# A change to a kernel

A Trainium2 kernel in raw Bass. Each change is traced through the code before it is run; then its result is given, and at the end why.

## The inputs

From the reference program:

~~~python
D_MODEL = 1024
BATCH = 1
SEQ = 1024
DEPTH = 1
PLE_DIM = 256
D_POOL = D_MODEL // 2
POOL_WINDOWS = (2, 4, 8, 16)
N_POOL_GROUPS = len(POOL_WINDOWS)
POOL_GROUP_DIM = D_POOL // N_POOL_GROUPS
SB_HEADS = 8
SB_HEAD_DIM = 64
D_SB = SB_HEADS * SB_HEAD_DIM
Q_BLOCK = 128
D_FF = ((8 * D_MODEL // 3 + 255) // 256) * 256
D_IN = D_POOL + 3 * D_SB + 2 * D_MODEL
RMS_EPS = 1e-6
A_HEADS = 8
A_HEAD_DIM = 64
A_WIDTH = A_HEADS * A_HEAD_DIM
DECAY_LORA = 64
ICLR_LORA = 64
DECAY_SCALE = 0.6065306597
GN_EPS = 64e-5
B_HEADS = 8
QK_NOPE_DIM = 64
QK_ROPE_DIM = 32
V_HEAD_DIM = 64
Q_LORA_RANK = 256
KV_LORA_RANK = 128
B_WIDTH = B_HEADS * V_HEAD_DIM
ROPE_THETA = 10000.0
NORM_EPS = 1e-6
N_BRANCHES = 2
SHIFT_COLS = 3 * A_WIDTH + DECAY_LORA + ICLR_LORA
IN_COLS = SHIFT_COLS + A_WIDTH + Q_LORA_RANK + KV_LORA_RANK + QK_ROPE_DIM + B_WIDTH + N_BRANCHES * D_MODEL
_drawn_inputs = setup_inputs
def setup_inputs(seed=0):
    out = dict(first_inputs(seed))
    for name, value in second_inputs(seed + 1).items():
        if name != "x":
            out[name + "_2"] = value
    return out
def setup_inputs(seed=0):
    import zlib
    import numpy as np
    out = dict(_drawn_inputs(seed))
    spreads = {}
    factors = {'pool_scale': 3.754,
     'norm_ple': 8.0,
     'b_gate_2': 8.0,
     'k_k_2': 48.2,
     'gn_bias_2': 57.728,
     'g_q_2': 8.0,
     'g_kv_2': 7.702,
     'w0_2': 3.371,
     'w_decay_up_2': 6.325,
     'w_iclr_up_2': 2.88,
     'k_a_2': 8.0,
     'gn_gain_2': 8.0}
    for name, (base, spread) in spreads.items():
        noise = np.random.default_rng([zlib.crc32(name.encode()), seed]).standard_normal(out[name].shape)
        drawn = base * np.exp(spread * noise) if base else spread * noise
        out[name] = __import__('jax').numpy.asarray(drawn.astype(out[name].dtype))
    for name, factor in factors.items():
        out[name] = (out[name] * factor).astype(out[name].dtype)
    return out
~~~

## The kernel

This version passes the check below. Parts that the changes do not touch are left out, as marked.

~~~python
from contextlib import ExitStack
import numpy as np
import concourse.bass as bass
from concourse import mybir
F32 = mybir.dt.float32
F32R = mybir.dt.float32r
I32 = mybir.dt.int32
ACT = mybir.ActivationFunctionType
ALU = mybir.AluOpType
AX = mybir.AxisListType
P = 128
D = 1024
S = 1024
# ... lines 14 to 20 stand in the diff
PAIRS = 4
HD = 64
FF = 2816
FF_TILES = FF // P
FF_CHUNKS = (8, 8, 6)
assert sum(FF_CHUNKS) == FF_TILES
GN_EPS = 64e-5
DECAY = 0.6065306597
CH = 64
NC = HALF // CH
LEVELS = 5
ROPE = 32
ROPE_THETA = 10000.0
MLA_SCALE = (HD + ROPE) ** -0.5
ROUND = 1.5 * 2.0 ** 23
TWO_PI = (6.28125, 1.93500518798828125e-3, 3.0199159819e-07)
PI_BELOW = 3.1415925
CONST = {}
_at = 0
for _name, _width in (("ident", P), ("mean", P), ("headsum", P),
                      ("sb_mask", P), ("mla_mask", P), ("pair_ident", HD), ("strict_t", HD), ("strict", HD),
                      ("incl_t", HD), ("lev0", HD), ("lev0_t", HD), ("lev1", HD), ("lev2", HD), ("lev3", HD),
                      ("lev4", HD), ("lev5", HD), ("rope_sum", P), ("pool_count", 64), ("reset", HALF),
                      ("rope", 8)):
    CONST[_name] = (_at, _at + _width)
    _at += _width
N_CONST = _at
VEC = {}
_at = 0
for _name, _width in (("norm_mix", 8), ("norm_ffn", 8), ("norm_ple", 8), ("norm_final", 8), ("pool_scale", 4),
                      ("g_pre", 8), ("g_post", 8), ("b_gate", 16), ("mu", 13), ("w0", 4), ("a0", 4), ("k_k", 4),
                      ("k_a", 4), ("r_k", 4), ("gn_gain", 4), ("gn_bias", 4), ("g_q", 2), ("g_kv", 1)):
    VEC[_name] = _at
    _at += _width
N_VEC = _at
BLK = {"pool": 0}
TILE = {"pool": 0}
def _stage(name, after, blocks, tiles):
    BLK[name] = BLK[after] + blocks
    TILE[name] = TILE[after] + tiles
_stage("sb", "pool", 4, 4)
_stage("merge", "sb", 16, 16)
_stage("out", "merge", 24, 32)
_stage("ffn", "out", 8, 8)
_stage("ple", "ffn", 2 * FF_TILES + KT * len(FF_CHUNKS), 2 * FF_TILES + KT * len(FF_CHUNKS))
_stage("mla", "ple", 16, 16)
_stage("rwkv", "mla", 4 + 2 * 4, 4 + 5 * 4)
_stage("merge2", "rwkv", 2 + 4 * 8, 2 + 10 * 4)
_stage("out2", "merge2", 8, 16)
_stage("end", "out2", 8, 8)
class Core:
    def __init__(self, nc, ctx):
        self.nc, self.ctx, self.sems = nc, ctx, {}
        self.ahead, self.half = {}, {}
    def sem(self, name):
        if name not in self.sems:
            self.sems[name] = self.ctx.enter_context(self.nc.semaphore(name))
        return self.sems[name]
    def at(self, name, offset, shape, dt=F32):
        return self.nc.alloc_sbuf_tensor_at(name, [P, *shape], dt, offset=offset)
def layout(nc, ctx):
    k = Core(nc, ctx)
    kb = 1024
    W = 16512
    K = W + 24 * kb
    H = K + 10 * kb
# ... lines 87 to 92 left out
    k.const = k.at("const", K, [N_CONST])
    k.vec = k.at("vec", V + 12 * kb, [N_VEC])
    k.one = k.at("one", V + 12 * kb + 4 * N_VEC, [1])
    k.h_hi = k.at("h_hi", H, [KT, S], F32R)
    k.h_lo = k.at("h_lo", H + 32 * kb, [KT, S], F32R)
    k.x = k.at("x_res", X, [KT, S])
    k.inv = k.at("inv", V, [S])
    k.tmp0 = k.at("tmp0", V + 4 * kb, [S])
    k.tmp1 = k.at("tmp1", V + 8 * kb, [S])
    k.tmp = [k.tmp0, k.tmp1]
    k.sq = [k.tmp0, k.tmp1]
    k.sq_ple = [k.at(f"sq_ple{n}", C + (24 + 4 * n) * kb, [S]) for n in range(2)]
    k.sumsq = k.at("sumsq", C + 56 * kb, [S])
    k.std = k.at("std", C + 60 * kb, [S])
    k.u_pad = k.at("u_pad", X, [16 + S])
    k.win = [k.at(f"win{n}", X + (n + 1) * 4160, [16 + S]) for n in range(2)]
    k.pooled = k.at("pooled", X + 3 * 4160, [S])
    k.ya_hi = k.at("ya_hi", C, [4, S], F32R)
    k.ya_lo = k.at("ya_lo", C + 16 * kb, [4, S], F32R)
    k.yb_hi = k.at("yb_hi", C + 32 * kb, [4, S], F32R)
    k.yb_lo = k.at("yb_lo", C + 48 * kb, [4, S], F32R)
    k.sb_q = [k.at(f"sb_q{h}", X + 4 * h * kb, [S]) for h in range(2)]
    k.sb_k = k.at("sb_k", X + 8 * kb, [S])
    k.sb_v = k.at("sb_v", X + 12 * kb, [KT, P])
    k.sb_a = k.at("sb_a", X + 16 * kb, [2, S])
    k.sb_f = k.at("sb_f", X + 24 * kb, [2, S])
    k.sb_vt = k.at("sb_vt", V + 4 * kb, [S])
    k.sb_o = k.at("sb_o", V + 4 * kb, [KT, P])
    k.sb_at = k.at("sb_at", V + 8 * kb, [2, HALF])
    k.merged = k.at("merged", X, [KT, S])
    k.x_again = k.at("x_again", C, [KT, S])
    k.hid_hi = k.at("hid_hi", C, [SUB, S], F32R)
    k.hid_lo = k.at("hid_lo", C + 32 * kb, [SUB, S], F32R)
    k.p_raw = k.at("p_raw", C + 16 * kb, [2, S])
    k.p_hi = k.at("p_hi", C, [2, S], F32R)
    k.p_lo = k.at("p_lo", C + 8 * kb, [2, S], F32R)
    k.cq_hi = k.at("cq_hi", X, [2, S], F32R)
    k.cq_lo = k.at("cq_lo", X + 8 * kb, [2, S], F32R)
    k.ckv_hi = k.at("ckv_hi", X + 16 * kb, [1, S], F32R)
    k.ckv_lo = k.at("ckv_lo", X + 20 * kb, [1, S], F32R)
    k.trig = k.at("trig", X + 24 * kb, [S])
    k.inv_q = k.at("inv_q", X + 28 * kb, [S])
    k.inv_kv = k.at("inv_kv", C, [S])
    k.mla_k = k.at("mla_k", C + 4 * kb, [S])
    k.mla_q = k.at("mla_q", C + 8 * kb, [S])
    k.mla_v = k.at("mla_v", C + 12 * kb, [2, KT, HD])
    k.mla_p = k.at("mla_p", C + 16 * kb, [2, S])
    k.mla_o = k.at("mla_o", C + 24 * kb, [KT, P])
    k.mla_gate = k.at("mla_gate", C + 28 * kb, [S])
    k.mla_vt = k.at("mla_vt", V + 4 * kb, [S])
    k.mla_out = k.at("mla_out", C + 32 * kb, [4, S])
    k.mla_pt = k.at("mla_pt", V + 8 * kb, [2, HALF])
    k.latent = k.at("latent", C + 32 * kb, [3, S])
    k.latent_sq = k.at("latent_sq", C + 44 * kb, [3, S])
    k.latent_std = k.at("latent_std", C + 56 * kb, [2, S])
    k.pos = k.at("pos", V + 4 * kb, [S], I32)
    k.angle = k.at("angle", V + 8 * kb, [S])
    k.turns = k.at("turns", X + 16 * kb, [S])
    k.pe_raw = k.at("pe_raw", X + 20 * kb, [S])
# ... lines 152 to 157 stand in the diff
    at = X + 3 * 4128
    k.rw_z = k.at("rw_z", at, [S])
    k.rw_sg = k.at("rw_sg", at + 4 * kb, [S])
    k.rw_b = k.at("rw_b", at + 8 * kb, [S])
    k.rw_kk = k.at("rw_kk", at + 12 * kb, [S])
    k.rw_centred = k.at("rw_centred", at + 16 * kb, [HALF])
    k.rw_s = k.at("rw_s", at + 18 * kb, [HD])
    k.rw_pc = k.at("rw_pc", at + 18 * kb + 256, [S // CH])
    assert at + 18 * kb + 320 <= C
    k.rw_up = k.at("rw_up", K + 4 * N_CONST + 32, [P])
    k.rw_d = k.at("rw_d", V + 4 * kb, [S])
    k.rw_e = k.at("rw_e", V + 8 * kb, [S])
    k.rw_t = [k.at(f"rw_t{n}", V + (4 + 2 * n) * kb, [HALF]) for n in range(3)]
    k.gate_out = k.at("gate_out", V + 4 * kb, [S])
    k.rw_rstd = k.at("rw_rstd", V + 10 * kb, [HALF])
    k.rw_l = k.at("rw_l", C, [S])
    k.rw_wdad = k.at("rw_wdad", C + 4 * kb, [S])
    k.rw_out = k.at("rw_out", C + 8 * kb, [2, HALF])
    at = C + 12 * kb
    for name in ("rp", "kkp", "bq", "kq", "be", "ke", "rkv"):
        k.ahead[name] = [k.at(f"rw_{name}{g}", at + 2 * g * kb, [NC, HD]) for g in range(2)]
        at += 4 * kb
    for name in ("lt", "akt", "xm", "xt", "t1", "arbt", "arkt", "kkp_tm", "v_tm", "be_tm", "ke_tm", "akv"):
        k.half[name] = k.at(f"rw_{name}", at, [NC, HD])
        at += 2 * kb
    assert at <= V
    for name, room in (("w1_t", "lt"), ("u0", "xm"), ("u", "t1"), ("s", "akt"), ("y", "akv")):
        k.half[name] = k.half[room]
    k.back = [k.at(f"back{n}", at, [S]) for n, at in enumerate([X + 4 * n * kb for n in (0, 1, 2, 5, 6)] + [C, C + 4 * kb])]
    k.yb2_hi, k.yb2_lo, k.ya2_hi, k.ya2_lo = (k.at(name, H + 16 * n * kb, [PAIRS, S], F32R)
                                              for n, name in enumerate(("yb2_hi", "yb2_lo", "ya2_hi", "ya2_lo")))
    k.x1_again = k.at("x1_again", C, [KT, S])
    k.dps = nc.alloc_psum_tensor("dps", [P, 2, S], F32)
    k.aps = nc.alloc_psum_tensor("aps", [P, 4, HALF], F32)
    return k
def const(k, name, lo=0, hi=P):
    a, b = CONST[name]
    return k.const[lo:hi, a:b]
def vec(k, name, n):
    return k.vec[:, bass.ds(n + VEC[name], 1)] if not isinstance(n, int) else k.vec[:, VEC[name] + n:VEC[name] + n + 1]
def one(t, n):
    return t[:, n, :] if isinstance(n, int) else t[:, bass.ds(n, 1), :].rearrange("p a t -> p (a t)")
def dense(k, pe, blk, slot, sub, rhs_hi, rhs_lo, n_k, pair, use, done, rows=P, ready=None,
          first=True, last=True):
    pe.wait_ge(k.sem("w_split"), blk + 1)
    if first:
        pe.wait_ge(k.sem(f"pair{pair}_out"), use + 1)
    for t in range(n_k):
        if ready is not None:
            pe.wait_ge(k.sem(ready[0]), ready[1] + t + 1)
        for n, (w, x) in enumerate(((k.w_hi, rhs_hi), (k.w_hi, rhs_lo), (k.w_lo, rhs_hi))):
            for h in range(2):
                mm = k.nc.tensor.matmul(k.dps[0:rows, pair, h * HALF:(h + 1) * HALF], w[:, slot, sub + t, 0:rows],
                                        x(t)[:, h * HALF:(h + 1) * HALF],
                                        start=first and t == 0 and n == 0, stop=last and t == n_k - 1 and n == 2)
    if done is not None:
        mm.then_inc(k.sem(done), 1)
def dense_part(k, pe, blk, slot, pair, use, done, lo, hi):
    if lo == 0:
        pe.wait_ge(k.sem("w_split"), blk + 1)
        pe.wait_ge(k.sem(f"pair{pair}_out"), use + 1)
    for n in range(lo, hi):
        t, h = n // 6, n % 2
        w, x = ((k.w_hi, k.h_hi), (k.w_hi, k.h_lo), (k.w_lo, k.h_hi))[n % 6 // 2]
        mm = k.nc.tensor.matmul(k.dps[:, pair, h * HALF:(h + 1) * HALF], w[:, slot, t, :], x[:, t, h * HALF:(h + 1) * HALF],
                                start=n < 2, stop=n >= 6 * KT - 2, skip_group_check=True)
    if hi == 6 * KT:
        mm.then_inc(k.sem(done), 1)
def stat(k, pe, norm):
    pe.wait_ge(k.sem("sumsq_done"), KT * (norm + 1) + 2)
    for h in range(2):
        mm = k.nc.tensor.matmul(k.aps[:, h, :], const(k, "mean"), k.sumsq[:, h * HALF:(h + 1) * HALF],
                                start=True, stop=True)
    mm.then_inc(k.sem("stat_done"), 1)
def fixed_wait(k, act):
    act.wait_ge(k.sem("vec_loaded"), 16)
def split_act(k, act, n, gain=None, src=None):
    src = k.x if src is None else src
    scale = 1.0 if gain is None else vec(k, gain, n)
    if not isinstance(n, int):
        fixed_wait(k, act)
    k.nc.scalar.activation(one(k.h_hi, n), one(src, n), ACT.Copy, scale=scale).then_inc(k.sem("h_hi_done"), 1)
def split_dve(k, dve, fill, n, gain=None, src=None):
    src = k.x if src is None else src
    dve.wait_ge(k.sem("h_hi_done"), n + (KT * fill + 1))
    if gain is None:
        ins = k.nc.vector.tensor_tensor(one(k.h_lo, n), one(src, n), one(k.h_hi, n).bitcast(F32), ALU.subtract)
    else:
        ins = k.nc.vector.scalar_tensor_tensor(one(k.h_lo, n), one(src, n), vec(k, gain, n),
                                               one(k.h_hi, n).bitcast(F32), ALU.mult, ALU.subtract)
    ins.then_inc(k.sem("h_lo_done"), 1)
def square_wait(k, act, norm, n):
    act.wait_ge(k.sem("sumsq_done"), n + (KT * norm + 1))
def square_act(k, act, norm, n, sq, waited=False):
    if not waited:
        square_wait(k, act, norm, n)
    if not isinstance(n, int) and not waited:
        fixed_wait(k, act)
    k.nc.scalar.activation(sq, one(k.x, n), ACT.Square).then_inc(k.sem("sq_done"), 1)
def sumsq_begin(k, dve, norm):
    if norm:
        dve.wait_ge(k.sem("stat_done"), norm)
    k.nc.vector.memset(k.sumsq[:, :], 0.0).then_inc(k.sem("sumsq_zero"), 1)
    dve.wait_ge(k.sem("sumsq_zero"), norm + 1)
def sumsq_dve(k, dve, norm, n, sq):
    dve.wait_ge(k.sem("sumsq_done"), n + (KT * norm + 2))
    dve.wait_ge(k.sem("sq_done"), n + (KT * norm + 1))
    k.nc.vector.tensor_tensor(k.sumsq[:, :], k.sumsq[:, :], sq, ALU.add).then_inc(k.sem("sumsq_done"), 1)
def inv_act(k, act, norm):
    act.wait_ge(k.sem("stat_done"), norm + 1)
    k.nc.scalar.activation(k.std[:, :], k.aps[:, 0:2, :].rearrange("p a b -> p (a b)"), ACT.Sqrt,
                           bias=EPS).then_inc(k.sem("std_done"), 1)
def inv_dve(k, dve, norm):
    dve.wait_ge(k.sem("std_done"), norm + 1)
    k.nc.vector.reciprocal(k.inv[:, :], k.std[:, :]).then_inc(k.sem("inv_done"), 1)
    dve.wait_ge(k.sem("inv_done"), norm + 1)
def rows(x):
    return lambda t: x[:, t, :]
def entry_act(k, act, x_t):
    for q in range(4):
        act.dma_start(k.x[:, 2 * q:2 * q + 2, :], x_t[:, 2 * q:2 * q + 2, :]).then_inc(k.sem(f"x_loaded{q}"), 16)
    act.wait_ge(k.sem("vec_loaded"), 16)
    for n in range(KT):
        if n % 2 == 0:
            act.wait_ge(k.sem(f"x_loaded{n // 2}"), 16)
# ... lines 283 to 288 stand in the diff
    for n in range(KT):
        split_dve(k, dve, 0, n, "norm_mix")
        sumsq_dve(k, dve, 0, n, k.sq[n % 2][:, :])
    inv_dve(k, dve, 0)
def pool_pe(k, pe):
    for g in range(POOL_GROUPS):
        dense(k, pe, BLK["pool"] + g, g % 2, 0, rows(k.h_hi), rows(k.h_lo), KT, g % 2, g // 2, "blk_done",
              ready=("h_lo_done", 0) if g == 0 else None)
        if g == 0:
            pe.wait_ge(k.sem("const_loaded"), 16)
            stat(k, pe, 0)
def pool_dve(k, dve):
    v = k.nc.vector
    dve.wait_ge(k.sem("const_loaded"), 16)
    v.memset(k.u_pad[:, 0:16], 0.0).then_inc(k.sem("u_zero"), 1)
    sums = 0
    for g, w in enumerate(WINDOWS):
        dve.wait_ge(k.sem("blk_done"), BLK["pool"] + g + 1)
        if g == 0:
            dve.wait_ge(k.sem("inv_done"), 1)
            dve.wait_ge(k.sem("u_zero"), 1)
        v.tensor_tensor(k.u_pad[:, 16:], k.dps[:, g % 2, :], k.inv[:, :], ALU.mult).then_inc(k.sem(f"pair{g % 2}_out"), 1)
        dve.wait_ge(k.sem(f"pair{g % 2}_out"), g // 2 + 2)
        src, reach, step = k.u_pad, 1, 1
        while step < w:
            dst = k.win[0] if src is not k.win[0] else k.win[1]
            v.tensor_tensor(dst[:, reach:], src[:, reach:], src[:, reach - step:16 + S - step],
                            ALU.add).then_inc(k.sem("win_done"), 1)
            sums += 1
            dve.wait_ge(k.sem("win_done"), sums)
            src, step = dst, 2 * step
            reach += step
        if g:
            dve.wait_ge(k.sem("pool_hi_done"), g)
        a = CONST["pool_count"][0] + 16 * g
        v.tensor_tensor(k.pooled[:, 0:16], src[:, 16:32], k.const[:, a:a + 16], ALU.mult).then_inc(k.sem("head_done"), 1)
        v.scalar_tensor_tensor(k.pooled[:, 16:], src[:, 32:], 1.0 / w, k.u_pad[:, 32:], ALU.mult,
                               ALU.subtract).then_inc(k.sem("body_done"), 1)
        dve.wait_ge(k.sem("head_done"), g + 1)
        v.tensor_tensor(k.pooled[:, 0:16], k.pooled[:, 0:16], k.u_pad[:, 16:32], ALU.subtract).then_inc(k.sem("pooled_done"), 1)
        dve.wait_ge(k.sem("pool_hi_done"), g + 1)
        v.tensor_tensor(k.ya_lo[:, g, :], k.pooled[:, :], k.ya_hi[:, g, :].bitcast(F32),
                        ALU.subtract).then_inc(k.sem("pool_lo_done"), 1)
def pool_act(k, act):
    for g in range(POOL_GROUPS):
        act.wait_ge(k.sem("body_done"), g + 1)
        act.wait_ge(k.sem("pooled_done"), g + 1)
        k.nc.scalar.activation(k.ya_hi[:, g, :], k.pooled[:, :], ACT.Copy).then_inc(k.sem("pool_hi_done"), 1)
UNITS = [(0, b) for b in range(KT)] + [(1, b) for b in range(KT - 1, -1, -1)]
N_UNITS = len(UNITS)
TURNS = [(u, first, min(4, b + 1 - first)) for u, (h, b) in enumerate(UNITS) for first in range(0, b + 1, 4)]
N_TURNS = len(TURNS)
UNIT_END = [max(g for g, t in enumerate(TURNS) if t[0] == u) for u in range(N_UNITS)]
HEAD_END = [max(g for g, t in enumerate(TURNS) if UNITS[t[0]][0] == h) for h in range(2)]
def unit_turns(u):
    return [g for g, t in enumerate(TURNS) if t[0] == u]
def sb_z(k, u):
    return k.aps[:, 2 * (u % 2):2 * (u % 2) + 2, :].rearrange("p a b -> p (a b)")
def sb_turned(k, g):
    return k.dps[:, 1 - g % 2, 0:HALF]
def sb_sums(k, h):
    return k.dps[:, 1 - h, HALF:]
# ... lines 351 to 356 stand in the diff
        dense(k, pe, blk + 1, 1, 0, rows(k.h_hi), rows(k.h_lo), KT, 1, use, "blk_done")
        dense(k, pe, blk + 2, 0, 0, rows(k.h_hi), rows(k.h_lo), KT, 0, use + 1, "blk_done")
        def scores(u):
            h, b = UNITS[u]
            if u >= 2:
                pe.wait_ge(k.sem("sb_beta_done"), i * N_UNITS + (u - 1))
            for lo in range(0, (b + 1) * P, HALF):
# ... lines 364 to 370 stand in the diff
            pe.wait_ge(k.sem("sb_a_done"), i * N_UNITS + (u + 1))
            if g >= 2:
                pe.wait_ge(k.sem("sb_at_done"), i * N_TURNS + (g - 1))
            for t in range(n):
                mm = k.nc.tensor.transpose(sb_turned(k, g)[:, t * P:(t + 1) * P], k.sb_a[:, u % 2, (first + t) * P:(first + t + 1) * P], ident)
            mm.then_inc(k.sem("sb_t_done"), 1)
        def values(g):
            u, first, n = TURNS[g]
            h, b = UNITS[u]
            pe.wait_ge(k.sem("sb_at_done"), i * N_TURNS + (g + 1))
            for t in range(n):
                mm = mul(sb_sums(k, h)[:, b * HD:(b + 1) * HD], k.sb_at[:, g % 2, t * P:(t + 1) * P],
                         k.sb_v[:, first + t, h * HD:(h + 1) * HD], start=g in (0, HEAD_END[0] + 1) and t == 0,
                         stop=first + t == b, skip_group_check=True)
            mm.then_inc(k.sem("sb_pv_done"), 1)
        pe.wait_ge(k.sem("pair0_out"), use + 2)
        pe.wait_ge(k.sem("pair1_out"), use + 2)
        pe.wait_ge(k.sem("sb_y_done"), i + 1)
        scores(0)
        pe.wait_ge(k.sem("pair0_out"), use + 3)
        for b in range(KT):
            mm = k.nc.tensor.transpose(k.aps[:, 2 + b // 4, (b % 4) * P:(b % 4 + 1) * P], k.sb_vt[:, b * P:(b + 1) * P], ident)
        mm.then_inc(k.sem("sb_vtr_done"), 1)
        pe.wait_ge(k.sem("sb_v_done"), i + 1)
        scores(1)
        for s in range(2, N_UNITS + 2):
            if s < N_UNITS:
                scores(s)
            for g in unit_turns(s - 2):
                turn(g)
                if g:
                    values(g - 1)
        values(N_TURNS - 1)
        pe.wait_ge(k.sem("pool_lo_done"), POOL_GROUPS)
        pe.wait_ge(k.sem("sb_o_done"), i * 2 + 1)
        dense(k, pe, blk + 3, 1, 0, lambda t: one(k.ya_hi, i), lambda t: one(k.ya_lo, i), 1, 1, use + 1, "blk_done")
        pe.wait_ge(k.sem("sb_o_done"), i * 2 + 2)
        for b in range(KT):
            mm = k.nc.tensor.transpose(k.aps[:, b // 4, b % 4 * P:(b % 4 + 1) * P], k.sb_o[:, b, :], ident)
        mm.then_inc(k.sem("sb_ot_done"), 1)
def sb_dve(k, dve):
    v = k.nc.vector
    v.memset(k.zero[:, :], 0.0)
    v.memset(k.sb_q[0][HD:P, :], 0.0)
    v.memset(k.sb_q[1][0:HD, :], 0.0).then_inc(k.sem("sb_pad_done"), 1)
    dve.wait_ge(k.sem("sb_pad_done"), 1)
    dve.sem_inc(k.sem("sb_y_done"), 1)
    with dve.Fori(0, PAIRS) as i:
        blk, use = i * 4 + BLK["sb"], i * 2 + TILE["sb"] // 2
        dve.wait_ge(k.sem("blk_done"), blk + 1)
        for h, head in enumerate(HEADS):
            ins = v.scalar_tensor_tensor(k.sb_q[h][head, :], k.dps[head, 0, :], HD ** -0.5, k.inv[head, :], ALU.mult, ALU.mult)
        ins.then_inc(k.sem("pair0_out"), 1)
        dve.wait_ge(k.sem("blk_done"), blk + 2)
        v.tensor_tensor(k.sb_k[:, :], k.dps[:, 1, :], k.inv[:, :], ALU.mult).then_inc(k.sem("pair1_out"), 1)
        dve.wait_ge(k.sem("blk_done"), blk + 3)
        v.tensor_tensor(k.sb_vt[:, :], k.dps[:, 0, :], k.inv[:, :], ALU.mult).then_inc(k.sem("pair0_out"), 1)
        for u in range(N_UNITS):
            w = (UNITS[u][1] + 1) * P
# ... lines 430 to 441 left out
        v.tensor_tensor(one(k.yb_lo, i), k.aps[:, 0:2, :].rearrange("p a b -> p (a b)"), one(k.yb_hi, i).bitcast(F32),
                        ALU.subtract).then_inc(k.sem("sb_y_done"), 1)
def sb_act(k, act):
    a = k.nc.scalar
    def copy(i, g):
# ... lines 447 to 450 left out
        a.activation(k.sb_at[:, g % 2, 0:n * P], sb_turned(k, g)[:, 0:n * P], ACT.Copy).then_inc(k.sem("sb_at_done"), 1)
    def take(i, h):
        act.wait_ge(k.sem("sb_pv_done"), i * N_TURNS + (HEAD_END[h] + 1))
        a.activation(k.sb_o[:, :, h * HD:(h + 1) * HD], sb_sums(k, h).rearrange("p (a b) -> p a b", a=KT), ACT.Copy).then_inc(k.sem("sb_o_done"), 1)
    with act.Fori(0, PAIRS) as i:
        act.wait_ge(k.sem("sb_vtr_done"), i + 1)
        for s in range(N_UNITS + 2):
            if s < N_UNITS:
                z, w = sb_z(k, s), (UNITS[s][1] + 1) * P
# ... lines 460 to 463 left out
            if s == 0:
                a.activation(k.sb_v[:, :, :].rearrange("p a b -> p (a b)"), k.aps[:, 2:4, :].rearrange("p a b -> p (a b)"),
                             ACT.Copy).then_inc(k.sem("sb_v_done"), 1)
# ... lines 467 to 478 left out
        a.activation(one(k.ya_hi, i), k.dps[:, 1, :], ACT.Copy, scale=vec(k, "pool_scale", i)).then_inc(k.sem("sb_ya_hi_done"), 1)
        act.wait_ge(k.sem("sb_ot_done"), i + 1)
        fixed_wait(k, act)
        a.activation(one(k.yb_hi, i), k.aps[:, 0:2, :].rearrange("p a b -> p (a b)"), ACT.Copy).then_inc(k.sem("sb_yb_hi_done"), 1)
# ... lines 483 to 569 left out
    before, blk, tile = 0, BLK["ffn"], TILE["ffn"]
    for c, n in enumerate(FF_CHUNKS):
        yield c, n, before, blk, tile, blk + 2 * n, tile + 2 * n
        before, blk, tile = before + n, blk + 2 * n + KT, tile + 2 * n + KT
def ffn_pe(k, pe):
    for c, n_f, before, blk, tile, blk_d, tile_d in ffn_places():
# ... lines 576 to 586 left out
    for c, n_f, before, blk, tile, blk_d, tile_d in ffn_places():
# ... lines 588 to 610 left out
def ffn_act(k, act):
    a = k.nc.scalar
    for c, n_f, before, blk, tile, blk_d, tile_d in ffn_places():
        with act.Fori(0, n_f) as i:
# ... lines 615 to 618 left out
            a.activation(one(k.hid_hi, i), k.tmp1[:, :], ACT.Copy).then_inc(k.sem("hid_hi_done"), 1)
# ... lines 620 to 654 left out
def ple_act(k, act, p_t):
# ... lines 656 to 659 left out
    for t in range(2):
        a.activation(k.p_hi[:, t, :], k.p_raw[:, t, :], ACT.Copy).then_inc(k.sem("p_hi_done"), 1)
# ... lines 662 to 690 left out
def latent_pe(k, pe):
    b = BLK["mla"]
    mul = k.nc.tensor.matmul
# ... lines 694 to 699 left out
    for h in range(2):
        mm = mul(k.aps[:, h, :], const(k, "rope_sum", HD, P), k.pe_raw[HD:P, h * HALF:(h + 1) * HALF], start=True, stop=True)
    mm.then_inc(k.sem("pe_sum_done"), 1)
    pe.wait_ge(k.sem("latent_sq_done"), 1)
    for h in range(2):
        mm = mul(k.aps[:, 2 + h, :], const(k, "mean"), k.latent_sq[:, 2, h * HALF:(h + 1) * HALF], start=True, stop=True)
# ... lines 706 to 708 left out
    for h in range(2):
        for n in range(2):
            mm = mul(k.aps[:, h, :], const(k, "mean"), k.latent_sq[:, n, h * HALF:(h + 1) * HALF], start=n == 0, stop=n == 1)
    mm.then_inc(k.sem("latent_stat_done"), 1)
def latent_dve(k, dve):
    v = k.nc.vector
    r = CONST["rope"][0]
    col = lambda n: k.const[:, r + n:r + n + 1]
# ... lines 717 to 741 left out
    v.reciprocal(k.inv_kv[:, :], k.latent_std[:, 0, :]).then_inc(k.sem("latent_inv_done"), 1)
    dve.wait_ge(k.sem("latent_hi_done"), 1)
    v.scalar_tensor_tensor(k.ckv_lo[:, 0, :], k.latent[:, 2, :], vec(k, "g_kv", 0), k.ckv_hi[:, 0, :].bitcast(F32),
                           ALU.mult, ALU.subtract).then_inc(k.sem("latent_lo_done"), 1)
    for n in range(2):
        dve.wait_ge(k.sem("latent_hi_done"), n + 2)
        v.scalar_tensor_tensor(k.cq_lo[:, n, :], k.latent[:, n, :], vec(k, "g_q", n), k.cq_hi[:, n, :].bitcast(F32),
                               ALU.mult, ALU.subtract).then_inc(k.sem("latent_lo_done"), 1)
    dve.wait_ge(k.sem("latent_std_done"), 2)
    v.reciprocal(k.inv_q[:, :], k.latent_std[:, 1, :]).then_inc(k.sem("latent_inv_done"), 1)
    dve.wait_ge(k.sem("latent_inv_done"), 2)
def latent_act(k, act):
    a = k.nc.scalar
    act.wait_ge(k.sem("angle_done"), 8)
    a.activation(k.trig[:, :], k.angle[:, :], ACT.Sin).then_inc(k.sem("sin_done"), 1)
    act.wait_ge(k.sem("pair1_out"), LATENT_USE + 2)
    a.activation(k.latent_sq[:, 2, :], k.latent[:, 2, :], ACT.Square).then_inc(k.sem("latent_sq_done"), 1)
    act.wait_ge(k.sem("pe_sum_done"), 1)
    a.activation(k.mla_k[HD:P, :], k.aps[HD:P, 0:2, :].rearrange("p a b -> p (a b)"), ACT.Copy).then_inc(k.sem("pe_key_done"), 1)
    a.activation(k.ckv_hi[:, 0, :], k.latent[:, 2, :], ACT.Copy, scale=vec(k, "g_kv", 0)).then_inc(k.sem("latent_hi_done"), 1)
    for n in range(2):
        act.wait_ge(k.sem(f"pair{n}_out"), LATENT_USE + 3)
        a.activation(k.latent_sq[:, n, :], k.latent[:, n, :], ACT.Square).then_inc(k.sem("latent_sq_done"), 1)
        a.activation(k.cq_hi[:, n, :], k.latent[:, n, :], ACT.Copy, scale=vec(k, "g_q", n)).then_inc(k.sem("latent_hi_done"), 1)
    for n, (bank, width) in enumerate(((2, 128), (0, 256))):
        act.wait_ge(k.sem("latent_stat_done"), n + 1)
        a.activation(k.latent_std[:, n, :], k.aps[:, bank:bank + 2, :].rearrange("p a b -> p (a b)"), ACT.Sqrt, bias=EPS,
                     scale=D / width).then_inc(k.sem("latent_std_done"), 1)
MLA_USE0 = LATENT_USE + 2
MLA_USES = 5
MLA_USE1 = LATENT_USE + 2
GROUPS = [(b, g, min(4, b + 1 - g)) for b in range(KT) for g in range(0, b + 1, 4)]
N_GROUPS = len(GROUPS)
def mla_pe(k, pe):
    mla_queries_pe(k, pe, 0, 0)
    mla_keys_pe(k, pe, 0, 0)
    with pe.Fori(0, PAIRS - 1) as i:
        mla_pair_pe(k, pe, i, False)
    mla_pair_pe(k, pe, PAIRS - 1, True)
def mla_block(i):
    return i * 2 + (BLK["mla"] + 4)
def mla_use(i, h):
    return i * MLA_USES + (MLA_USE0 + 2 * h)
def mla_queries_pe(k, pe, i, h):
    if h == 0:
        pe.wait_ge(k.sem("latent_lo_done"), 3)
    dense(k, pe, mla_block(i), 0, 3 * h, rows(k.cq_hi), rows(k.cq_lo), 2, 0, mla_use(i, h), "mla_proj_done")
def mla_keys_pe(k, pe, i, h):
    dense(k, pe, mla_block(i), 0, 3 * h + 2, rows(k.ckv_hi), rows(k.ckv_lo), 1, 0, mla_use(i, h) + 1, "blk_done" if h else "mla_proj_done")
def mla_pair_pe(k, pe, i, end):
    mul, ident = k.nc.tensor.matmul, const(k, "ident")
    for h in range(2):
        def scores(b):
            n = i * 16 + (8 * h + b + 1)
            r = b % 2
            if b >= 2:
                pe.wait_ge(k.sem("mla_exp_done"), n - 2)
            for lo in range(0, (b + 1) * P, HALF):
                hi = min(lo + HALF, (b + 1) * P)
# ... lines 801 to 807 stand in the diff
            c = i * 2 * N_GROUPS + (N_GROUPS * h + g)
            pe.wait_ge(k.sem("mla_exp_done"), i * 16 + (8 * h + b + 1))
            if g:
                pe.wait_ge(k.sem("mla_pt_done"), c)
            for t in range(n):
                mm = k.nc.tensor.transpose(k.dps[:, 1, t * P:(t + 1) * P], k.mla_p[:, b % 2, (first + t) * P:(first + t + 1) * P], ident)
            mm.then_inc(k.sem("mla_t_done"), 1)
        def values(g):
            b, first, n = GROUPS[g]
            pe.wait_ge(k.sem("mla_pt_done"), i * 2 * N_GROUPS + (N_GROUPS * h + g + 1))
            for t in range(n):
                mm = mul(k.dps[:, 1, HALF + b * HD:HALF + (b + 1) * HD], k.mla_pt[:, g % 2, t * P:(t + 1) * P],
                         k.mla_v[:, h, first + t, :], start=g == 0 and t == 0, stop=first + t == b, skip_group_check=True)
            mm.then_inc(k.sem("mla_pv_done"), 1)
        def ahead(step):
            if h == 0:
                step(k, pe, i, 1)
            elif not end:
# ... lines 826 to 833 stand in the diff
        if h == 0:
            pe.wait_ge(k.sem("mla_out_done"), i + 1)
        scores(1)
        pe.wait_ge(k.sem("mla_v_done"), i * 2 + (h + 1))
        if h:
            pe.wait_ge(k.sem("mla_o_done"), i * 2 + 1)
        g = 0
        for s in range(2, KT + 2):
            if s < KT:
                scores(s)
            elif s == KT:
                ahead(mla_queries_pe)
            else:
                ahead(mla_keys_pe)
            while g < N_GROUPS and GROUPS[g][0] == s - 2:
                turn(g)
                if g:
                    values(g - 1)
                g += 1
        values(N_GROUPS - 1)
        if h == 0:
            dense(k, pe, mla_block(i) + 1, 1, 0, rows(k.h_hi), rows(k.h_lo), KT, 0, i * MLA_USES + (MLA_USE0 + 4), "blk_done")
    pe.wait_ge(k.sem("mla_o_done"), i * 2 + 2)
    for b in range(KT):
        mm = k.nc.tensor.transpose(k.aps[:, 2 + b // 4, b % 4 * P:(b % 4 + 1) * P], k.mla_o[:, b, :], ident)
    mm.then_inc(k.sem("mla_yt_done"), 1)
def mla_dve(k, dve):
    dve.sem_inc(k.sem("mla_out_done"), 1)
    mla_proj_dve(k, dve, 0, 0)
    with dve.Fori(0, PAIRS - 1) as i:
        mla_pair_dve(k, dve, i, False)
    mla_pair_dve(k, dve, PAIRS - 1, True)
def mla_proj_dve(k, dve, i, h):
    v = k.nc.vector
    use = mla_use(i, h)
    dve.wait_ge(k.sem("mla_proj_done"), i * 3 + (2 * h + 1))
    v.tensor_tensor(k.mla_q[:, :], k.dps[:, 0, :], k.inv_q[:, :], ALU.mult).then_inc(k.sem("pair0_out"), 1)
    dve.wait_ge(k.sem("pair0_out"), use + 2)
    v.tensor_tensor(k.mla_q[HD:P, :], k.mla_q[HD:P, :], k.trig[HD:P, :], ALU.mult).then_inc(k.sem("mla_q_done"), 1)
    if h:
        dve.wait_ge(k.sem("blk_done"), mla_block(i) + 1)
    else:
        dve.wait_ge(k.sem("mla_proj_done"), i * 3 + 2)
    v.tensor_tensor(k.mla_k[0:HD, :], k.dps[0:HD, 0, :], k.inv_kv[0:HD, :], ALU.mult).then_inc(k.sem("mla_k_done"), 1)
    v.tensor_tensor(k.mla_vt[HD:P, :], k.dps[HD:P, 0, :], k.inv_kv[HD:P, :], ALU.mult).then_inc(k.sem("pair0_out"), 1)
def mla_pair_dve(k, dve, i, end):
    v = k.nc.vector
    for h in range(2):
        for b in range(KT):
            n = i * 16 + (8 * h + b + 1)
            r = b % 2
            dve.wait_ge(k.sem("mla_s_done"), n)
            v.tensor_reduce(k.mla_max[:, r, 0:1], k.aps[:, 2 * r:2 * r + 2, :].rearrange("p a b -> p (a b)")[:, 0:(b + 1) * P],
                            AX.X, ALU.max).then_inc(k.sem("mla_max_done"), 1)
            dve.wait_ge(k.sem("mla_max_done"), n)
            v.tensor_scalar(k.mla_max[:, r, 1:2], k.mla_max[:, r, 0:1], -MLA_SCALE, None, ALU.mult).then_inc(k.sem("mla_neg_done"), 1)
        if h == 0:
            mla_proj_dve(k, dve, i, 1)
        elif not end:
            mla_proj_dve(k, dve, i + 1, 0)
        dve.wait_ge(k.sem("mla_exp_done"), i * 16 + 8 * (h + 1))
        v.reciprocal(k.mla_sum[:, 1, h, :], k.mla_sum[:, 0, h, :]).then_inc(k.sem("mla_rsum_done"), 1)
        dve.wait_ge(k.sem("mla_rsum_done"), i * 2 + (h + 1))
        dve.wait_ge(k.sem("mla_pv_done"), i * 2 * N_GROUPS + N_GROUPS * (h + 1))
        v.tensor_tensor(k.mla_o[:, :, h * HD:(h + 1) * HD], k.dps[:, 1, HALF:2 * HALF].rearrange("p (a b) -> p a b", a=KT),
# ... lines 899 to 904 left out
    v.tensor_tensor(one(k.mla_out, i), k.aps[:, 2:4, :].rearrange("p a b -> p (a b)"), k.mla_gate[:, :], ALU.mult).then_inc(k.sem("mla_out_done"), 1)
    dve.wait_ge(k.sem("mla_out_done"), i + 2)
def mla_act(k, act):
    a = k.nc.scalar
    with act.Fori(0, PAIRS) as i:
        for h in range(2):
            act.wait_ge(k.sem("mla_vtr_done"), i * 2 + (h + 1))
            a.activation(k.mla_v[:, h, :, :].rearrange("p a b -> p (a b)"), k.dps[:, 1, 0:HALF], ACT.Copy).then_inc(k.sem("mla_v_done"), 1)
            g = 0
            for s in range(KT + 2):
                while g < N_GROUPS and GROUPS[g][0] == s - 2:
# ... lines 916 to 920 left out
                    a.activation(k.mla_pt[:, g % 2, 0:w], k.dps[:, 1, 0:w], ACT.Copy).then_inc(k.sem("mla_pt_done"), 1)
                    g += 1
                if s < KT:
# ... lines 924 to 926 left out
                    a.activation(k.mla_p[:, r, 0:(s + 1) * P], k.aps[:, 2 * r:2 * r + 2, :].rearrange("p a b -> p (a b)")[:, 0:(s + 1) * P],
# ... lines 928 to 934 left out
        self.sem, self.names = sem, names
# ... lines 936 to 959 left out
class Half:
    def __init__(self, k, i, g):
        self.k, self.i, self.g = k, i, g
        self.tokens = slice(g * HALF, (g + 1) * HALF)
    def at(self, steps, name):
        n = len(steps.names)
        return self.i * (2 * n) + (self.g * n + steps.names.index(name) + 1)
    def wait(self, engine, steps, name):
        engine.wait_ge(self.k.sem(steps.sem), self.at(steps, name))
def bank(k, name):
    return k.aps[:, PRODUCTS.names.index(name) % BANKS, :]
# ... lines 971 to 975 left out
def masked(k, name):
    return const(k, name).rearrange("p (a b) -> p a b", a=1).to_broadcast([P, NC, HD])
def both(k, out, lhs, rhs, start=True, stop=True):
    for head in HEADS:
        mm = k.nc.tensor.matmul(out[head], lhs[head], rhs[head], start=start, stop=stop, skip_group_check=True)
    return mm
def rw_pe(k, pe):
    mul = k.nc.tensor.matmul
# ... lines 984 to 995 left out
def rw_pair_pe(k, pe, i, before):
    mul = k.nc.tensor.matmul
    blk, use0, use1 = rw_block(i), i * RW_USES + (RW_USE0 + 1), i * RW_USES + RW_USE1
    pe.wait_ge(k.sem("rw_up_loaded"), i * 16 + 16)
    for n, (use, done) in enumerate(((use0, "rw_w_done"), (use1, "rw_a_done"))):
        pe.wait_ge(k.sem(f"pair{n}_out"), use + 2)
        for h in range(2):
            mm = mul(k.dps[:, n, h * HALF:(h + 1) * HALF], k.rw_up[HEADS[n], :], k.rw_wdad[HEADS[n], h * HALF:(h + 1) * HALF],
# ... lines 1004 to 1006 left out
    for h in range(2):
        mm = mul(k.aps[:, h, :], const(k, "headsum"), k.rw_e[:, h * HALF:(h + 1) * HALF], start=True, stop=True)
# ... lines 1009 to 1016 left out
def rw_half_pe(k, pe, u, before, tiles):
# ... lines 1018 to 1023 left out
        for at in range(filled, min(filled + n, 6 * KT * len(tiles))):
# ... lines 1025 to 1027 left out
    def free(name):
# ... lines 1029 to 1034 left out
    def turned(name, lhs):
        ident = const(k, "pair_ident")
        fill(1)
        for c in range(NC):
            mm = both(k, bank(k, name)[:, c * CH:(c + 1) * CH], lhs[:, c, :], ident)
        mm.then_inc(product, 1)
    u.wait(pe, AHEAD, "rk")
    k.nc.tensor.matmul(bank(k, "rk"), const(k, "headsum"), flat(made["rkv"]), start=True, stop=True).then_inc(product, 1)
# ... lines 1043 to 1048 left out
    free("ak_t")
    each_chunk("ak_t", made["kq"], made["kkp"])
    free("rb_t")
    each_chunk("rb_t", made["bq"], made["rp"])
    free("rk_t")
    each_chunk("rk_t", made["kq"], made["rp"])
    free("kkp_tm")
    turned("kkp_tm", made["kkp"])
    free("v_tm")
    fill(1)
    for c in range(NC):
        t = slice(u.g * HALF + c * CH, u.g * HALF + (c + 1) * CH)
        mm = both(k, bank(k, "v_tm")[:, c * CH:(c + 1) * CH], k.rw_v[:, t], const(k, "pair_ident"))
# ... lines 1062 to 1064 left out
    free("akv")
    u.wait(pe, COPIES, "v_tm")
    each_chunk("akv", m["akt"], m["v_tm"])
    free("be_tm")
    turned("be_tm", made["be"])
    free("ke_tm")
    turned("ke_tm", made["ke"])
    for l in LEVEL_STEPS:
        free(f"t{l}")
# ... lines 1074 to 1077 left out
        if l < LEVELS:
            free(f"x{l}")
            each_chunk(f"x{l}", m["xt"], m["t1"], FILL_LEVEL)
        free(f"xt{l}")
        each_chunk(f"xt{l}", m["t1"], m["xt"], FILL_LEVEL)
    free("u0")
# ... lines 1084 to 1086 left out
    free("w1_t")
# ... lines 1088 to 1091 left out
    for c in range(NC):
        at = slice(c % 2 * HD, (c % 2 + 1) * HD)
        u.wait(pe, VALUES, f"s{c - 1}" if c else "s_in")
        fill(FILL_S)
        both(k, k.aps[:, 0, at], m["w1_t"][:, c, :], m["s"][:, c, :]).then_inc(product, 1)
        both(k, k.aps[:, 1, at], m["ke_tm"][:, c, :], m["v_tm"][:, c, :], stop=False)
        u.wait(pe, VALUES, f"u{c}")
        fill(FILL_U)
        both(k, k.aps[:, 1, at], m["be_tm"][:, c, :], m["u"][:, c, :], start=False).then_inc(product, 1)
    if before is not None:
        before.wait(pe, Y_COPIES, "std")
    for c in range(NC):
        t = slice(c * CH, (c + 1) * CH)
        fill(FILL_Y)
        both(k, k.aps[:, 3, t], m["s"][:, c, :], made["rp"][:, c, :], stop=False)
        both(k, k.aps[:, 3, t], m["v_tm"][:, c, :], m["arkt"][:, c, :], start=False, stop=False)
        mm = both(k, k.aps[:, 3, t], m["u"][:, c, :], m["arbt"][:, c, :], start=False)
    mm.then_inc(k.sem("rw_y_product"), 1)
    fill(6 * KT * len(tiles))
def rw_result_pe(k, pe, u, name):
    src, wait = {"mean": (flat(k.half["y"]), (Y_COPIES, "y")), "var": (k.rw_out[:, u.g, :], (Y_COPIES, "sq"))}[name]
    u.wait(pe, *wait)
    k.nc.tensor.matmul(k.aps[:, 3, :], const(k, "headsum"), src, start=True, stop=True).then_inc(k.sem("rw_y_product"), 1)
# ... lines 1115 to 1140 left out
def rw_pair_dve(k, dve, i, before):
# ... lines 1142 to 1157 left out
    for h in range(2):
        t = slice(h * HALF, (h + 1) * HALF)
        v.tensor_tensor_scan(k.rw_l[:, t], const(k, "reset"), k.rw_sg[:, t], 0.0, ALU.mult, ALU.add).then_inc(k.sem("rw_l_done"), 1)
# ... lines 1161 to 1187 left out
def rw_ahead_dve(k, dve, u, steps):
# ... lines 1189 to 1193 left out
    mul = lambda name, x, y: v.tensor_tensor(out[name], x, y, ALU.mult)
    for n in steps:
        name = AHEAD.names[n]
        if name == "rp":
            u.wait(dve, EXPS, "p")
            ins = mul("rp", k.rw_r[:, ts], p[:, :])
        elif name == "kkp":
            u.wait(dve, EXPS, "pp")
            ins = mul("kkp", k.rw_kk[:, ts], pp[:, :])
        elif name == "bq":
            u.wait(dve, EXPS, "q")
            ins = mul("bq", k.rw_b[:, ts], q[:, :])
        elif name == "kq":
            ins = mul("kq", k.rw_k[:, ts], q[:, :])
# ... lines 1208 to 1210 left out
        elif name == "be":
            u.wait(dve, EXPS, "e")
            ins = mul("be", k.rw_b[:, ts], p[:, :])
        elif name == "ke":
            ins = mul("ke", k.rw_k[:, ts], p[:, :])
# ... lines 1216 to 1258 left out
def rw_chunks_dve(k, dve, u):
# ... lines 1260 to 1265 left out
    for c in range(NC):
        at = slice(c % 2 * HD, (c % 2 + 1) * HD)
        u.wait(dve, PRODUCTS, f"w1s{c}")
        v.scalar_tensor_tensor(m["u"][:, c, :], k.aps[:, 0, at], -1.0, m["u0"][:, c, :], ALU.mult, ALU.subtract).then_inc(made, 1)
# ... lines 1270 to 1274 left out
        v.scalar_tensor_tensor(out, m["s"][:, c, :], pc, k.aps[:, 1, at], ALU.mult, ALU.add).then_inc(made, 1)
def rw_result_dve(k, dve, u, step):
# ... lines 1277 to 1279 left out
    if step == "centred":
        u.wait(dve, Y_PRODUCTS, "mean")
        v.scalar_tensor_tensor(y[:, :], k.aps[:, 3, :], -1.0 / HD, flat(k.half["y"]), ALU.mult, ALU.add).then_inc(made, 1)
# ... lines 1283 to 1300 left out
def rw_act(k, act, w_up, branches, gates):
# ... lines 1302 to 1314 left out
    a.activation(k.ya2_hi[:, PAIRS - 1, :], k.rw_out[:, :, :].rearrange("p a b -> p (a b)"), ACT.Copy).then_inc(k.sem("branch_hi_done"), 1)
    gate_load(k, act, 0, 1, gates)
def rw_pair_act(k, act, i, before, w_up, branches, gates):
# ... lines 1318 to 1330 left out
    a.activation(k.rw_d[:, :], k.aps[:, 0:2, :].rearrange("p a b -> p (a b)"), ACT.Sqrt).then_inc(k.sem("rw_kk_root_done"), 1)
# ... lines 1332 to 1350 left out
def rw_gate_act(k, act, u, n, gates):
# ... lines 1352 to 1359 left out
    k.nc.scalar.activation(k.gate_out[:, :], k.dps[:, pair, :], ACT.Copy).then_inc(k.sem(f"pair{pair}_out"), 1)
# ... lines 1361 to 1364 left out
def rw_half_act(k, act, u, before, after, branches, gates):
# ... lines 1366 to 1368 left out
    def copy(name):
        u.wait(act, PRODUCTS, name)
        a.activation(flat(m[name]), bank(k, name), ACT.Copy).then_inc(k.sem("rw_copy"), 1)
# ... lines 1372 to 1401 left out
def rw_result_act(k, act, u, step):
    a = k.nc.scalar
    done = k.sem("rw_y_copy")
    if step == "y":
        u.wait(act, Y_PRODUCTS, "y")
        a.activation(flat(k.half["y"]), k.aps[:, 3, :], ACT.Copy).then_inc(done, 1)
# ... lines 1408 to 1411 left out
    else:
        u.wait(act, Y_PRODUCTS, "var")
        a.activation(k.rw_rstd[:, :], k.aps[:, 3, :], ACT.Sqrt, bias=GN_EPS, scale=1.0 / HD).then_inc(done, 1)
# ... lines 1415 to 1429 left out
def back_act(k, act):
    act.wait_ge(k.sem("blk_done"), BLK["merge2"])
    for n in range(BACK):
        act.wait_ge(k.sem(f"branch_loaded{n}"), 16)
        k.nc.scalar.activation(back_tile(k, n)[0], k.back[n][:, :], ACT.Copy).then_inc(k.sem("branch_hi_done"), 1)
# ... lines 1435 to 1529 left out
def stream_sync(k, sp, w_stream, n_blk, consts):
    for s in range(2):
        sp.dma_start(k.w_raw[:, s], w_stream[s]).then_inc(k.sem(f"w_loaded{s}"), 16)
    sp.dma_start(k.const[:, :], consts).then_inc(k.sem("const_loaded"), 16)
# ... lines 1534 to 1559 left out
def program(nc, ctx, t, n_blk, out):
# ... lines 1561 to 1563 left out
    def _(sp):
        sp.dma_start(k.vec[:, :], t["vec"]).then_inc(k.sem("vec_loaded"), 16)
        stream_sync(k, sp, t["w_stream"], n_blk, t["const"])
# ... lines 1567 to 1620 left out
def constants():
    c = np.zeros((P, N_CONST), np.float32)
# ... lines 1623 to 1625 left out
    put("ident", p == q)
    put("mean", 1.0 / D)
    put("headsum", p // HD == q // HD)
    put("sb_mask", np.where(q >= p, NEG, 0.0))
    put("mla_mask", np.where(q > p, NEG, 0.0))
# ... lines 1631 to 1642 left out
    put("reset", (np.arange(HALF) % CH != 0)[None, :])
# ... lines 1644 to 1658 left out
        b, at = np.zeros((P, SUB, P), np.float32), 0
# ... lines 1660 to 1729 left out
def kernel(**inputs):
# ... lines 1731 to 1733 left out
    arrays = {"x_t": np.ascontiguousarray(tiles(i["x"][0].T)), "p_t": np.ascontiguousarray(tiles(i["p"][0, 0].T)),
              "w_stream": stream(i), "vec": vectors(i), "const": constants(),
# ... lines 1736 to 1747 left out
~~~

## The check

Each version is built for the chip and then run in the instruction-level simulator with its race detector on. The run must end, and the outputs must be finite and agree with the reference within bounds. A version can fail by a data race, a semaphore race, a deadlock, NaN or inf, wrong values, a read of memory that it has not written, or a refusal by the build. The simulator fills memory that was never written with NaN and refuses most reads of bytes that still belong to an earlier tile.

## Change 1, to the kernel above

~~~diff
--- before.py
+++ after.py
@@ -14,7 +14,7 @@
 HALF = 512
 KT = D // P
 SUB = 8
-NEG = -1.0e30
+NEG = -2.0 ** 100
 EPS = 1e-6
 POOL_GROUPS = 4
 WINDOWS = (2, 4, 8, 16)
@@ -152,6 +152,9 @@
     free = V + 12 * kb + 4 * N_VEC + 32
     k.mla_max = k.at("mla_max", free, [2, 2])
     k.mla_sum = k.at("mla_sum", free + 32, [2, 2, KT])
+    k.ident_r = k.at("ident_r", free + 160, [P], F32R)
+    k.sb_mask_r = k.at("sb_mask_r", free + 160 + 512, [P], F32R)
+    k.mla_mask_r = k.at("mla_mask_r", K + 4 * N_CONST + 32 + 512, [P], F32R)
     k.zero = k.at("zero", free + 160, [1])
     k.rw_pad = [k.at(f"rw_{name}", X + 4128 * n, [S + 1]) for n, name in enumerate("rkv")]
     k.rw_r, k.rw_k, k.rw_v = (t[:, 1:S + 1] for t in k.rw_pad)
@@ -283,6 +286,9 @@
         split_act(k, act, n, "norm_mix")
         square_act(k, act, 0, n, k.sq[n % 2][:, :])
     inv_act(k, act, 0)
+    act.wait_ge(k.sem("const_loaded"), 16)
+    for out, name in ((k.ident_r, "ident"), (k.sb_mask_r, "sb_mask"), (k.mla_mask_r, "mla_mask")):
+        k.nc.scalar.activation(out[:, :], const(k, name), ACT.Copy).then_inc(k.sem("masks_done"), 1)
 def entry_dve(k, dve):
     dve.wait_ge(k.sem("vec_loaded"), 16)
     sumsq_begin(k, dve, 0)
@@ -351,6 +357,7 @@
 def sb_pe(k, pe):
     mul, ident = k.nc.tensor.matmul, const(k, "ident")
     pe.wait_ge(k.sem("sb_pad_done"), 1)
+    pe.wait_ge(k.sem("masks_done"), 3)
     with pe.Fori(0, PAIRS) as i:
         blk, use = i * 4 + BLK["sb"], i * 2 + TILE["sb"] // 2
         dense(k, pe, blk, 0, 0, rows(k.h_hi), rows(k.h_lo), KT, 0, use, "blk_done")
@@ -364,7 +371,7 @@
                 hi = min(lo + HALF, (b + 1) * P)
                 mm = mul(sb_z(k, u)[:, lo:hi], k.sb_q[h][:, b * P:(b + 1) * P], k.sb_k[:, lo:hi],
                          start=True, stop=False, skip_group_check=True)
-            mm = mul(sb_z(k, u)[:, b * P:(b + 1) * P], ident, const(k, "sb_mask"), start=False, stop=True, skip_group_check=True)
+            mm = mul(sb_z(k, u)[:, b * P:(b + 1) * P], k.ident_r[:, :], k.sb_mask_r[:, :], start=False, stop=True, skip_group_check=True)
             mm.then_inc(k.sem("sb_z_done"), 1)
         def turn(g):
             u, first, n = TURNS[g]
@@ -801,7 +808,7 @@
                 mm = mul(k.aps[:, 2 * r + lo // HALF, 0:hi - lo], k.mla_q[:, b * P:(b + 1) * P], k.mla_k[:, lo:hi],
                          start=True, stop=False, skip_group_check=True)
             at = b * P % HALF
-            mm = mul(k.aps[:, 2 * r + b * P // HALF, at:at + P], ident, const(k, "mla_mask"), start=False, stop=True, skip_group_check=True)
+            mm = mul(k.aps[:, 2 * r + b * P // HALF, at:at + P], k.ident_r[:, :], k.mla_mask_r[:, :], start=False, stop=True, skip_group_check=True)
             mm.then_inc(k.sem("mla_s_done"), 1)
         def turn(g):
             b, first, n = GROUPS[g]
@@ -826,8 +833,7 @@
                 step(k, pe, i + 1, 0)
         pe.wait_ge(k.sem("pair0_out"), mla_use(i, h) + 3)
         for b in range(KT):
-            mm = mul(k.dps[:, 1, b * HD:(b + 1) * HD], k.mla_vt[HD:P, b * P:(b + 1) * P], const(k, "ident", HD, P)[:, HD:P],
-                     start=True, stop=True)
+            mm = k.nc.tensor.transpose(k.dps[:, 1, b * HD:(b + 1) * HD], k.mla_vt[HD:P, b * P:(b + 1) * P], const(k, "ident", HD, P)[:, HD:P])
         mm.then_inc(k.sem("mla_vtr_done"), 1)
         pe.wait_ge(k.sem("mla_q_done"), i * 2 + (h + 1))
         scores(0)
~~~

### Trace

1. The diff, hunk by hunk.
 - `NEG` goes from `-1.0e30` to `-2.0 ** 100`; it fills the `sb_mask` columns of `const`.
 - `layout`: adds `ident_r` at `free + 160`, `sb_mask_r` at `free + 672` and `mla_mask_r` at `K + 4 * N_CONST + 544`, each 128 F32R columns (512 bytes). The context line for `k.zero` at `free + 160` stays.
 - `entry_act`: waits for `const_loaded`, then makes three copies, each incrementing `masks_done`.
 - `sb_pe`: waits for `masks_done` at 3.
 - SB and MLA `scores`: the mask matmul takes F32R operands into banks of `aps`.
 - MLA V turn: a matmul against the identity becomes `transpose` into `dps[:, 1, 0:512]`.

2. `NEG`. Is the new constant safe under float32r rounding? It is a power of two, about -1.27e30, so its mantissa is empty and a shorter format holds it exactly. The identity's 0 and 1 are exact too. Zero times -2^100 is zero, not NaN. The sum over K adds one non-zero term per output, so the mask itself is finite and closes.

3. Space near K. `N_CONST`: five of 128 are 640; eleven of 64 (pair_ident, strict_t, strict, incl_t, lev0, lev0_t, lev1 to lev5) are 704, giving 1344; rope_sum gives 1472, pool_count 1536, reset 2048, rope 2056. In bytes that is 8224. `rw_up` occupies 8256 to 8768 after K. `mla_mask_r` occupies 8768 to 9280, below the 10240 where H begins. It is disjoint from `rw_up` and `const`.

4. Space at the end of V. `N_VEC` is 32 + 4 + 16 + 16 + 13 + 28 + 3 = 112, or 448 bytes. `free` is V + 12 KiB + 480. `mla_max` takes 16 bytes there; `mla_sum` takes 128 bytes from `free + 32`, ending at `free + 160`. `sb_mask_r` ends at `free + 1184`, which is V + 12 KiB + 1664. The definition of V is left out, but if H is followed by 64 KiB, X by 32 KiB and C by 64 KiB, the end is 16512 + 206 * 1024 + 1664 = 229120, below the 229376 bytes of 224 KiB. That base is inferred, so it supports no refusal.

5. Overlap inside that area. `k.ident_r = k.at("ident_r", free + 160, [P], F32R)` covers `free + 160` to `free + 672`. `k.zero = k.at("zero", free + 160, [1])` covers `free + 160` to `free + 164`. These are the same four bytes per partition as column 0 of `ident_r`. The kernel aliases many buffers by address, so the allocation itself does not separate them. Does anything write `zero` after the identity copy? `sb_dve` opens with `v.memset(k.zero[:, :], 0.0)`.

6. Order of the two writes. ACT writes `ident_r` in `entry_act`, before `pool_act`. DVE reaches `sb_dve` after `pool_dve`, whose last trip waits `pool_hi_done` at 4. That count comes from ACT instructions issued behind the mask copies on ACT's queue, which the Trainium skill's PSUM page calls strict FIFO. So the memset follows the copy: there is no race between them on the printed lines, and the memset has the last word.

7. Order against PE. `pe.wait_ge(k.sem("sb_pad_done"), 1)` precedes every SB mask matmul. The increment sits on the third memset of the same DVE queue, behind the memset of `zero`, and that queue is also FIFO. PE therefore reads column 0 after it has been cleared. The wait on `masks_done` at 3 covers the ACT copies. No printed line rewrites `ident_r`.

8. Arithmetic. By the skill's TensorE page, a matmul computes `lhsT.T @ rhs`, with `ident_r` stationary. Output row m is column m of `ident_r` applied to the mask. Column 0 should be 1 at partition 0; it is now 0 on all 128 partitions. Row 0 of every mask product is zero, and rows 1 to 127 are right.
 - SB, u = 0, b = 0: query 0 should have all 128 columns masked (`q >= p`), but keeps raw scores for keys 0 to 127.
 - SB, b = 3: query 384 keeps scores for keys 384 to 511. The last block, b = 7, does the same at query 896.
 - MLA (`q > p`): query 0 should see key 0 alone, but its softmax also takes keys 1 to 127; likewise query 128 * b in each block.
 The values read are matmul results already written with `start=True`, so they are finite and no unwritten memory is involved. Eight tokens get wrong attention in every head of both branches.

9. Could the clearing be undone or harmless? `zero` needs the value 0 for its readers, whose lines are left out; it does hold 0 after the memset. The identity's column has no second producer in print. Masks are not applied elsewhere in the printed lines. The suspicion stands.

10. Entry wait for deadlock. `const_loaded` comes from SP's `dma_start` of `consts`, issued after the first two `w_stream` loads with no wait on ACT printed before it. The `masks_done` wait is met by ACT before `pool_act`, and ACT needs only `stat_done` from PE in `pool_pe`, ahead of `sb_pe`. No cycle.

11. Operands. `ident_r` and the masks are produced by ACT into F32R tensors, as `h_hi` is. The mask matmul is K = 128, M = 128, N = 128 inside one bank. F32 and F32R matmuls of one group write the same fp32 words with `start=True` first, so accumulation holds.

12. V transpose. Input `mla_vt[HD:P, ...]` is 64 by 128 F32, identity is the 64 by 64 block at partitions 64 to 127, and output is 128 by 64 fp32 in bank `dps[:, 1, 0:HALF]`. Eight blocks fill 512 columns, one bank. The skill's PSUM page warns of half-word writes for 1- and 2-byte transposes only. The following `values` accumulate in the other half, another bank. It closes.

13. Forecast. The certain fault on every schedule is column 0 of the identity cleared by the memset of `zero`, leaving the first query of every 128-row block unmasked. It should show as finite values far from the reference. A refusal or race is less likely, since the orders in steps 6 and 7 hold.

Verdict before the run: it gives wrong values (chance of passing: 3 in 100).

### Result

The version read memory that it had not written, or went out of bounds.

~~~text
RuntimeError: Attempt to read data for sbuf tensor ident_r_114 (id: 71) accessed memory that's potentially conflicting with
  - zero_117 (line 80, 
~~~

## Trying a fix

Step 5 found this fault. The message, cut after `line 80`, refuses a read of `ident_r_114` as conflicting with `zero_117`: both start at `free + 160`. A repair must give `zero` 4 bytes of its own; the gap below H is bounded by printed offsets, unlike V's end.

~~~diff
--- before.py
+++ after.py
@@ -156,5 +156,5 @@
     k.sb_mask_r = k.at("sb_mask_r", free + 160 + 512, [P], F32R)
     k.mla_mask_r = k.at("mla_mask_r", K + 4 * N_CONST + 32 + 512, [P], F32R)
-    k.zero = k.at("zero", free + 160, [1])
+    k.zero = k.at("zero", K + 4 * N_CONST + 32 + 1024, [1])
     k.rw_pad = [k.at(f"rw_{name}", X + 4128 * n, [S + 1]) for n, name in enumerate("rkv")]
     k.rw_r, k.rw_k, k.rw_v = (t[:, 1:S + 1] for t in k.rw_pad)
~~~

`mla_mask_r` ends at K + 9280, where `zero` now takes 4 bytes, below H at K + 10240. The memset then leaves `ident_r` whole, so every diagonal block gets its mask in row 0 too. The risks are a left-out tensor in that gap, the inferred end of V, and a second fault in the F32R mask products or the V transpose that the refusal hid. All look small, so a pass is likely. Chance of passing: 90 in 100.

The patched version passed the check.

The patched version passed, so the refusal is gone and no second fault showed in the F32R mask products or the V transpose. Moving `zero` to K + 9280 cures the overlap without adding order or giving up any part of the change. The run does not prove the gap below H free of every left-out name, and the patched version was not run on a chip. No other printed place needs mending.

## Why change 1 failed

The check states the deciding rule: the simulator "refuses most reads of bytes that still belong to an earlier tile". The bytes belong to the name that wrote them last, and `v.memset(k.zero[:, :], 0.0)` comes between the ACT copy and PE's read. Before the change no other printed name covered the four bytes of `zero`, and the mask matmuls read the identity from `const`.

A chip would be harmed, by the code's own order (not run): column 0 of the identity would be 0, so output row 0 of each mask product would vanish and the first query of every 128-row block would stay unmasked.

The trace in hindsight. Steps 5 to 7 found the overlap and the order of the writes correctly. Step 13 went wrong: "It should show as finite values far from the reference." Its ranking of a refusal as "less likely" was wrong too: the orders in steps 6 and 7 rule out a race, but they are what brings the refusal. Step 8 asked about unwritten memory only for the matmul's results in PSUM ("no unwritten memory is involved"), never for the operand `ident_r` itself. What was left undone was to hold the order of steps 6 and 7 against the check's rule. The refusal comes at a mask matmul's read, before any output exists to compare.

Step 8's "Eight tokens" holds for the masks' row 0 in eight blocks, as a description of what the chip would compute (not run). The sums of steps 3 and 4 recount correctly. The patched version places `zero` just past the end that step 3 worked out for `mla_mask_r`.

To carry over. When a new buffer is placed by hand at an offset, compare its byte range with every neighbour, kept context lines included; if another name writes any of those bytes after the buffer's own write and before its read, this simulator refuses most such reads, before wrong values can reach an output.
